# A change to a kernel

A Trainium2 kernel in raw Bass. Each change is traced through the code before it is run; then its result is given, and at the end why.

## The inputs

From the reference program:

~~~python
D_MODEL = 1024
BATCH = 1
SEQ = 1024
DEPTH = 2
GRID_W = 64
CTX_LEN = 256
EPS = 1e-6
NEG_INF = -1e30
HEAD_DIM = 64
N_Q_HEADS = (D_MODEL // 2) // HEAD_DIM
N_KV_HEADS = N_Q_HEADS // 4
Q_GROUP = N_Q_HEADS // N_KV_HEADS
WINDOW = 128
BLOCK = 128
ROPE_BASE = 10000.0
ATT_WIDTH = N_Q_HEADS * HEAD_DIM
KV_WIDTH = N_KV_HEADS * HEAD_DIM
GM_WIDTH = D_MODEL // 2
GM_GROUPS = 8
GM_GROUP_DIM = GM_WIDTH // GM_GROUPS
CHUNK = 128
Q_END = ATT_WIDTH
KV_END = Q_END + 2 * KV_WIDTH
IN_WIDTH = KV_END + 2 * GM_WIDTH
MIX_WIDTH = ATT_WIDTH + GM_WIDTH
POOL_SIZES = (2, 4, 8, 16)
POOL_GROUPS = len(POOL_SIZES)
POOL_GROUP_DIM = D_MODEL // POOL_GROUPS
D_FF_DENSE = 256 * ((8 * D_MODEL // 3 + 255) // 256)
N_EXPERTS = 8
TOP_K = 2
D_FF_EXPERT = 7 * D_MODEL // 2
N_EVEN = (DEPTH + 1) // 2
N_ODD = DEPTH // 2
kernel_name = "hybrid_window_gmlp_pool_moe_dit"
_drawn_inputs = setup_inputs
def setup_inputs(seed: int = 0) -> dict:
    key = jax.random.key(seed)
    ks = jax.random.split(key, 24)
    D = D_MODEL
    f32 = jnp.float32
    nrm = lambda k, shp, s: jax.random.normal(k, shp, f32) * s
    return {
        "x": nrm(ks[0], (BATCH, SEQ, D), 1.0),
        "c": nrm(ks[1], (BATCH, D), 1.0),
        "ctx": nrm(ks[2], (BATCH, CTX_LEN, D), 1.0),
        "c_ctx": nrm(ks[3], (D,), 1.0),
        "w_ada": nrm(ks[4], (DEPTH, D, 6 * D), D ** -0.5),
        "b_ada": nrm(ks[5], (DEPTH, 6 * D), 0.02),
        "w_in": nrm(ks[6], (N_EVEN, D, IN_WIDTH), D ** -0.5),
        "attn_sink": nrm(ks[7], (N_EVEN, N_Q_HEADS), 1.0),
        "gm_gain": 1.0 + nrm(ks[8], (N_EVEN, GM_WIDTH), 0.1),
        "gm_w_s": nrm(ks[9], (N_EVEN, GM_GROUPS, CHUNK, CHUNK), CHUNK ** -0.5),
        "gm_b_s": 1.0 + nrm(ks[10], (N_EVEN, GM_GROUPS, CHUNK), 0.1),
        "w_out": nrm(ks[11], (N_EVEN, MIX_WIDTH, D), MIX_WIDTH ** -0.5),
        "ffn_w_gate": nrm(ks[12], (N_EVEN, D, D_FF_DENSE), D ** -0.5),
        "ffn_w_up": nrm(ks[13], (N_EVEN, D, D_FF_DENSE), D ** -0.5),
        "ffn_w_down": nrm(ks[14], (N_EVEN, D_FF_DENSE, D), D_FF_DENSE ** -0.5),
        "pool_w": nrm(ks[15], (N_ODD, POOL_GROUPS, POOL_GROUP_DIM, POOL_GROUP_DIM), POOL_GROUP_DIM ** -0.5),
        "pool_scale": 1.0 + nrm(ks[16], (N_ODD, D), 0.1),
        "router_w": nrm(ks[17], (N_ODD, D, N_EXPERTS), D ** -0.5),
        "moe_w_gate": nrm(ks[18], (N_ODD, N_EXPERTS, D, D_FF_EXPERT), D ** -0.5),
        "moe_w_up": nrm(ks[19], (N_ODD, N_EXPERTS, D, D_FF_EXPERT), D ** -0.5),
        "moe_w_down": nrm(ks[20], (N_ODD, N_EXPERTS, D_FF_EXPERT, D), D_FF_EXPERT ** -0.5),
        "final_gain": 1.0 + nrm(ks[21], (D,), 0.1),
    }
def setup_inputs(seed=0):
    import zlib
    import numpy as np
    out = dict(_drawn_inputs(seed))
    spreads = {}
    factors = {'attn_sink': 31.127}
    for name, (base, spread) in spreads.items():
        noise = np.random.default_rng([zlib.crc32(name.encode()), seed]).standard_normal(out[name].shape)
        drawn = base * np.exp(spread * noise) if base else spread * noise
        out[name] = __import__('jax').numpy.asarray(drawn.astype(out[name].dtype))
    for name, factor in factors.items():
        out[name] = (out[name] * factor).astype(out[name].dtype)
    return out
~~~

## The kernel

This version passes the check below. Parts that the changes do not touch are left out, as marked.

~~~python
from contextlib import ExitStack
import numpy as np
import concourse.bass as bass
from concourse import mybir
P = 128
D = 1024
SEQ = 1024
CTX_LEN = 256
DEPTH = 2
GRID_W = 64
EPS = 1e-6
NEG_INF = -1e30
HEAD = 64
# ... lines 14 to 17 left out
GM_GROUPS = 8
# ... lines 19 to 23 left out
N_EXPERTS = 8
TOP_K = 2
REST_VECTORS = [(0, v) for v in range(2, 6)] + [(1, v) for v in range(6)]
KD = D // P
TX = SEQ // P
TC = CTX_LEN // P
CHUNK_FF = 256
FB = CHUNK_FF // P
TOKENS = 512
TILES_PASS = TOKENS // P
ROUND = 16
WIDTHS = (128, 144, 160) + tuple(range(256, TOKENS + 1, ROUND))
MAX_PASSES = N_EXPERTS + (TOP_K * SEQ - N_EXPERTS) // TOKENS
MAX_PASSES_PAD = 16
SLOT_TILES = MAX_PASSES * TILES_PASS
LISTED_TILES = SLOT_TILES + TILES_PASS
def constants():
    f = np.float32
    out = {"ident": np.eye(P, dtype=f), "ones": np.ones((P, P), f)}
    axis = HEAD // 2
# ... lines 44 to 61 left out
    out["count_up"] = np.arange(MAX_PASSES_PAD, dtype=f)
    out["lanes"] = np.arange(P, dtype=f)
# ... lines 64 to 69 stand in the diff
    used = []
    def clear():
        nc.clear_and_free_semaphores(used)
        nc.all_engine_barrier(sem_only=True)
    def sem(name):
        used.append(nc.alloc_semaphore(f"{phase}_{name}"))
        return used[-1]
    ctx.callback(clear)
    return sem
def modulation_phase(nc, mod, dram, keep):
    F, R = mybir.dt.float32, mybir.dt.float32r
    ACT, ALU = mybir.ActivationFunctionType, mybir.AluOpType
    ctx = ExitStack()
    with ctx:
        def sb(n, s, d=F):
            return ctx.enter_context(nc.sbuf_tensor(f"mod_{n}", s, d))
        def ps(n, s):
            bank = ctx.enter_context(nc.psum_tensor(f"mod_{n}_ps", [P, 512], F))
# ... lines 88 to 90 left out
        sem = phase_semaphores(nc, ctx, "mod")
# ... lines 92 to 100 left out
        sums = sb("sums", [P, TX + TC])
        mean = sb("mean", [P, TX + TC])
        root = sb("root", [P, TX + TC])
        rstd = sb("rstd", [P, TX + TC])
# ... lines 105 to 108 left out
        small_ld, x_ld = sem("small_ld"), [sem(f"x_ld{i}") for i in range(3)]
# ... lines 110 to 112 left out
        squared, rooted, dchain, normed = sem("squared"), sem("rooted"), sem("dchain"), sem("normed")
        turned, whole, rounded, split = sem("turned"), sem("whole"), sem("rounded"), sem("split")
        CHUNKS = 2 * D // 512
        GROUPS = [(0, 4, 0), (4, 4, 0), (TX, TC, 2)]
        block = ctx.enter_context(nc.Block())
# ... lines 118 to 130 left out
        def _(pool):
            x_tiles = mod["x"].rearrange("a (t p) d -> p (a t) d", p=P)
            pool.dma_start(x_sb[:, 0:4, :], x_tiles[:, 0:4, :]).then_inc(x_ld[0], 16)
            pool.dma_start(x_sb[:, 4:TX, :], x_tiles[:, 4:TX, :]).then_inc(x_ld[1], 16)
            pool.dma_start(x_sb[:, TX:TX + TC, :], mod["ctx"].rearrange("a (t p) d -> p (a t) d", p=P)).then_inc(x_ld[2], 16)
# ... lines 136 to 241 left out
    F, R = mybir.dt.float32, mybir.dt.float32r
# ... lines 243 to 245 left out
        def sb(n, s, d=F):
            return ctx.enter_context(nc.sbuf_tensor(f"proj_{n}", s, d))
# ... lines 248 to 252 left out
        sem = phase_semaphores(nc, ctx, "proj")
# ... lines 254 to 268 left out
        rounded, split, mm, turned, turned_out, ready, chain, squared = (
            sem(n) for n in ("rounded", "split", "mm", "turned", "turned_out", "ready", "chain", "squared"))
# ... lines 271 to 277 left out
        block = ctx.enter_context(nc.Block())
# ... lines 279 to 360 left out
            def link(ins):
                chain_n[0] += 1
                ins.then_inc(chain, 1)
                dve.wait_ge(chain, chain_n[0])
# ... lines 365 to 418 left out
        def _(pool):
            pool.wait_ge(turned_out, len(turns))
def attention_phase(nc, sink, w_ada, dram, keep):
    F, R = mybir.dt.float32, mybir.dt.float32r
    ACT, ALU, AX = mybir.ActivationFunctionType, mybir.AluOpType, mybir.AxisListType
    ctx = ExitStack()
    with ctx:
        def sb(n, s, d=F):
            return ctx.enter_context(nc.sbuf_tensor(f"att_{n}", s, d))
        def ps(n, s):
            return ctx.enter_context(nc.psum_tensor(f"att_{n}_ps", s, F))
        sem = phase_semaphores(nc, ctx, "att")
# ... lines 431 to 433 left out
        mask_r = sb("mask_r", [P, 3 * P], R)
# ... lines 435 to 442 stand in the diff
        sink_exp, sums, total, inverse = ([sb(f"{n}{i}", [P, 1]) for i in range(3)] for n in ("sink_exp", "sums", "total", "inverse"))
# ... lines 444 to 450 left out
        ld, made, scored, chain, minus_ok, exp_ok = (sem(n) for n in ("ld", "made", "scored", "chain", "minus", "exp"))
        turned, copied, valued, scaled, inverse_ok, written = (
            sem(n) for n in ("turned", "copied", "valued", "scaled", "inverse_ok", "written"))
# ... lines 454 to 457 left out
        block = ctx.enter_context(nc.Block())
        @block.sync
        def _(sp):
            sp.dma_start(prob[0][:, 0:3 * P], dram["mask"]).then_inc(ld, 16)
            sp.dma_start(sinks[:, :], sink[0, :].partition_broadcast(P)).then_inc(ld, 16)
            def load_mod(j):
                layer, vec = REST_VECTORS[j // 2]
                if j >= 2:
                    sp.wait_ge(summed, (j - 1) * KD // 2)
# ... lines 467 to 484 stand in the diff
                n, h = STEPS[s]
# ... lines 486 to 537 left out
            def link(ins):
                chain_n[0] += 1
                ins.then_inc(chain, 1)
                dve.wait_ge(chain, chain_n[0])
# ... lines 542 to 623 left out
    F = mybir.dt.float32
# ... lines 625 to 627 left out
        def sb(n, s):
            return ctx.enter_context(nc.sbuf_tensor(f"rest_{n}", s, F))
        sem = phase_semaphores(nc, ctx, "rest")
        rows = [i for i, (layer, vec) in enumerate(REST_VECTORS) if vec < 3 or (layer, vec) == (1, 5)]
        columns = [i for i, (layer, vec) in enumerate(REST_VECTORS) if vec >= 3]
# ... lines 633 to 638 left out
        ld, row_mm, row_out, col_mm, biased, stored = (
            sem(n) for n in ("ld", "row_mm", "row_out", "col_mm", "biased", "stored"))
# ... lines 641 to 644 left out
        block = ctx.enter_context(nc.Block())
# ... lines 646 to 678 left out
        def _(act):
            for b in range(BLOCKS):
                act.wait_ge(raw_ld[b % 2], 16 * (b // 2 + 1))
                act.activation(keep["w_out_hi"][:, b * KB:(b + 1) * KB, :], raw[b % 2][:, :, :], ACT.Copy).then_inc(rounded, 1)
# ... lines 683 to 703 left out
    F, R = mybir.dt.float32, mybir.dt.float32r
# ... lines 705 to 707 left out
        def sb(n, s, d=F):
            return ctx.enter_context(nc.sbuf_tensor(f"mix_{n}", s, d))
# ... lines 710 to 714 left out
        sem = phase_semaphores(nc, ctx, "mix")
# ... lines 716 to 718 left out
        bias = sb("bias", [P, GM_GROUPS])
        gain = sb("gain", [P, GM])
        mean, root, rstd = sb("mean", [P, TX]), sb("root", [P, TX]), sb("rstd", [P, TX])
# ... lines 722 to 733 left out
        y_ps = [ps(f"y{i}", [P, 512]) for i in range(4)]
        ld, x_ld = sem("ld"), [sem(f"x_ld{i}") for i in range(2)]
        w_turned, w_copied, chain, rooted, v_ok, mixed, gm_ok = (
            sem(n) for n in ("w_turned", "w_copied", "chain", "rooted", "v_ok", "mixed", "gm_ok"))
        turned, cat_rounded, cat_split, y_mm, y_read, x_ok, squared, s_mean, s_root, s_rstd, x_normed = (
            sem(n) for n in ("turned", "cat_rounded", "cat_split", "y_mm", "y_read", "x_ok", "squared", "s_mean", "s_root",
                             "s_rstd", "x_normed"))
        x_st = [sem(f"x_st{i}") for i in range(2)]
        mean_ok = sem("mean_ok")
# ... lines 743 to 745 left out
        block = ctx.enter_context(nc.Block())
        x_tiles = gm["x"].rearrange("a (t p) d -> (a t) p d", p=P)
        @block.sync
        def _(sp):
            sp.dma_start(w_s[:, :, :], gm["w_s"].rearrange("a g t s -> t (a g) s")).then_inc(ld, 16)
            sp.dma_start(bias[:, :], gm["b_s"].rearrange("a g t -> t (a g)")).then_inc(ld, 16)
            sp.dma_start(gain[:, :], gm["gain"][0, :].partition_broadcast(P)).then_inc(ld, 16)
            for t in range(TX):
                if t >= 2:
                    sp.wait_ge(x_ok, t - 1)
                sp.dma_start(x_in[t % 2][:, :], x_tiles[t]).then_inc(x_ld[t % 2], 16)
        @block.gpsimd
        def _(pool):
            for t in range(TX):
                pool.wait_ge(x_normed, t + 1)
                pool.dma_start(dram["x2"][t * P:(t + 1) * P, :], x_new[t % 2][:, :]).then_inc(x_st[t % 2], 16)
                pool.dma_start(dram["xn"][t * P:(t + 1) * P, :], x_norm[t % 2][:, :]).then_inc(x_st[t % 2], 16)
            for i in range(2):
                pool.wait_ge(x_st[i], 32 * (TX // 2))
# ... lines 765 to 837 left out
            def link(ins):
                chain_n[0] += 1
                ins.then_inc(chain, 1)
                dve.wait_ge(chain, chain_n[0])
# ... lines 842 to 874 left out
            def norm(t):
                dve.wait_ge(squared, t + 1)
                dve.tensor_scalar(smean[:, t:t + 1], ssum[:, t:t + 1], 1.0 / D, EPS, ALU.mult, ALU.add).then_inc(s_mean, 1)
                dve.wait_ge(s_root, t + 1)
                dve.reciprocal(srstd[:, t:t + 1], sroot[:, t:t + 1]).then_inc(s_rstd, 1)
# ... lines 880 to 890 left out
    F = mybir.dt.float32
# ... lines 892 to 894 left out
        def sb(n, s, d=F):
            return ctx.enter_context(nc.sbuf_tensor(f"pool_{n}", s, d))
# ... lines 897 to 901 left out
        sem = phase_semaphores(nc, ctx, "pool")
        G = len(POOL_SIZES)
        GD = D // G
        band, edge, weights, x_norm = (keep[n] for n in ("pool_band", "pool_edge", "pool_weights", "xn_rows"))
        shift, scale, gate, scales = (sb(n, [P, D]) for n in ("shift", "scale", "gate", "scales"))
# ... lines 907 to 913 left out
        sums, root, rstd = (sb(n, [P, 2 * TX]) for n in ("sums", "root", "rstd"))
        eps = sb("eps", [P, 1])
        diff_ps = [ps(f"diff{i}", [P, 512]) for i in range(2)]
        turn_ps = [ps(f"turn{i}", [P, 4, P]) for i in range(2)]
        y_ps = [ps(f"y{i}", [P, 512]) for i in range(4)]
        turned, turned_out = sem("turned"), sem("turned_out")
        mod_ld, out_ld, x_st = (sem(n) for n in ("mod_ld", "out_ld", "x_st"))
        x_ld = [sem(f"x_ld{t}") for t in range(TX)]
        squared, rooted, ready = ([sem(f"{n}{i}") for i in range(2)] for n in ("squared", "rooted", "ready"))
        chain, eps_ok, scaled_ok, h_ok, diffed, copied, y_mm, y_read, x_ok, normed = (
            sem(n) for n in ("chain", "eps_ok", "scaled_ok", "h_ok", "diffed", "copied", "y_mm", "y_read", "x_ok", "normed"))
        block = ctx.enter_context(nc.Block())
        @block.sync
        def _(sp):
            for t in range(TX):
                sp.dma_start(x[:, t, :], dram["x2"][t * P:(t + 1) * P, :]).then_inc(x_ld[t], 16)
                if t == 0:
                    for i, to in enumerate((shift, scale)):
                        sp.dma_start(to[:, :], dram["pool_mod"][i, :].partition_broadcast(P)).then_inc(mod_ld, 16)
            sp.dma_start(gate[:, :], dram["pool_mod"][2, :].partition_broadcast(P)).then_inc(out_ld, 16)
            sp.dma_start(scales[:, :], pool_scale[0, :].partition_broadcast(P)).then_inc(out_ld, 16)
        @block.gpsimd
        def _(pool):
            for t in range(TX):
                pool.wait_ge(normed, t + 1)
                pool.dma_start(dram["x3"][t * P:(t + 1) * P, :], x[:, t, :]).then_inc(x_st, 16)
                pool.dma_start(dram["xn"][t * P:(t + 1) * P, :], x_norm[:, t, :]).then_inc(x_st, 16)
            pool.wait_ge(x_st, 32 * TX)
# ... lines 942 to 1011 left out
            def norm(t):
                act.wait_ge(x_ok, t + 1)
                sum_squares(1, t)
                act.wait_ge(ready[1], t + 1)
                act.activation(x_norm[:, t, :], x[:, t, :], ACT.Copy, scale=rstd[:, TX + t:TX + t + 1]).then_inc(normed, 1)
# ... lines 1017 to 1033 left out
            def link(ins):
                chain_n[0] += 1
                ins.then_inc(chain, 1)
                dve.wait_ge(chain, chain_n[0])
            def norm(which, t):
                i = which * TX + t
                dve.wait_ge(rooted[which], t + 1)
                dve.reciprocal(rstd[:, i:i + 1], root[:, i:i + 1]).then_inc(ready[which], 1)
                dve.wait_ge(ready[which], t + 1)
# ... lines 1043 to 1071 left out
def routing_phase(nc, router_w, dram, keep):
    F, I = mybir.dt.float32, mybir.dt.int32
    ACT, ALU, AX = mybir.ActivationFunctionType, mybir.AluOpType, mybir.AxisListType
    ctx = ExitStack()
    with ctx:
        def sb(n, s, d=F):
            return ctx.enter_context(nc.sbuf_tensor(f"route_{n}", s, d))
        def ps(n, s):
            bank = ctx.enter_context(nc.psum_tensor(f"route_{n}_ps", [P, 512], F))
# ... lines 1081 to 1083 left out
        sem = phase_semaphores(nc, ctx, "route")
        E = N_EXPERTS
        router = sb("router", [P, KD, E])
        before = sb("before", [P, P])
# ... lines 1088 to 1107 left out
        slot_f = sb("slot_f", [P, TOP_K, TX])
# ... lines 1109 to 1111 left out
        M = MAX_PASSES_PAD
        started, ended, here, part, counts = (sb(n, [P, M, E]) for n in ("started", "ended", "here", "part", "counts"))
# ... lines 1114 to 1122 stand in the diff
        turn_ps = [ps(f"turn{i}", [P, TOKENS]) for i in range(3)]
        logit_t_ps = [ps(f"logit_t{g}", [P, TOKENS]) for g in range(2)]
        logit_ps = ps("logit", [P, TX, E])
# ... lines 1126 to 1134 stand in the diff
        def _(sp):
            sp.dma_start(router[:, :, :], router_w.rearrange("a (k p) e -> p (a k) e", p=P)).then_inc(router_ld, 16)
            for to, name in ((before[:, :], "before"), (ones[:, :], "ones"), (keep["tokens"][:, :], "tokens")):
                sp.dma_start(to, dram[name]).then_inc(ld, 16)
            sp.dma_start(expert_of[:, :], dram["count_up"][0:E].partition_broadcast(P)).then_inc(ld, 16)
# ... lines 1140 to 1145 stand in the diff
        def _(pe):
# ... lines 1147 to 1154 left out
            for g in range(2):
                for k in range(KD):
# ... lines 1157 to 1162 left out
                    m.then_inc(turned, 1)
# ... lines 1164 to 1166 left out
            for t in range(TX):
# ... lines 1168 to 1182 stand in the diff
            for i in range(2 * KD):
                k = i % KD
                act.wait_ge(turned, i + 1)
                act.activation(h[i][:, :], turn_ps[i % 3][:, :], ACT.Identity, scale=keep["moe_cols"][:, 0, k:k + 1],
                               bias=keep["moe_cols"][:, 1, k:k + 1]).then_inc(h_ok, 1)
            act.wait_ge(gap_ok, 1)
            act.activation(gap_exp[:, :], gap[:, :], ACT.Exp).then_inc(exp_ok, 1)
        @block.vector
        def _(dve):
            chain_n = [0]
            def link(ins):
                chain_n[0] += 1
                ins.then_inc(chain, 1)
                dve.wait_ge(chain, chain_n[0])
            def over_tiles(ap):
                return ap.unsqueeze(1).to_broadcast([P, TX, E])
            for g in range(2):
# ... lines 1200 to 1206 stand in the diff
                m = dve.max(best[:, t, :], logits[:, t, :])
# ... lines 1208 to 1221 left out
            dve.tensor_tensor(keep["weight"][:, 1, :], gap_exp[:, :], keep["weight"][:, 0, :], ALU.mult)
# ... lines 1223 to 1246 left out
            link(dve.scalar_tensor_tensor(slots[:, :, :], over_tiles(starts[:, :]), float(TOKENS), ranks[:, :, :],
                                          ALU.mult, ALU.add))
# ... lines 1249 to 1265 stand in the diff
            def by_expert(ap):
                return ap.unsqueeze(1).to_broadcast([P, M, E])
# ... lines 1268 to 1278 left out
            link(dve.tensor_tensor(above[:, :, :], count[:, :].unsqueeze(2).to_broadcast([P, M, len(WIDTHS)]),
                                   width_of[:, :].unsqueeze(1).to_broadcast([P, M, len(WIDTHS)]), ALU.is_gt))
            link(dve.reduce_sum(table_f[:, 1, :], above[:, :, :], AX.X))
# ... lines 1282 to 1288 stand in the diff
    ctx = ExitStack()
    with ctx:
        def sb(n, s, d=F):
            return ctx.enter_context(nc.sbuf_tensor(f"out_{n}", s, d))
# ... lines 1293 to 1306 stand in the diff
        def _(sp):
            sp.dma_start(gain[:, :], final_gain.partition_broadcast(P)).then_inc(ld, 16)
            for t in range(TX):
                sp.dma_start(x[:, t, :], dram["x3"][t * P:(t + 1) * P, :]).then_inc(x_ld[t], 16)
            rows = out.rearrange("a (t p) d -> (a t) p d", p=P)
            for t in range(TX):
                sp.wait_ge(done, t + 1)
# ... lines 1314 to 1347 stand in the diff
                if t >= 2:
# ... lines 1349 to 1361 stand in the diff
    gate_w, up_w, down_w = weights
    ctx = ExitStack()
    with ctx:
        def sb(n, s, d=F):
            return ctx.enter_context(nc.sbuf_tensor(f"{name}_{n}", s, d))
        def ps(n):
            return ctx.enter_context(nc.psum_tensor(f"{name}_{n}", [P, TOKENS], F))
# ... lines 1369 to 1371 left out
        sem = phase_semaphores(nc, ctx, name)
# ... lines 1373 to 1385 left out
        y_out = sb("y_out", [P, 2, D])
        g_ps = [ps(f"g{f}") for f in range(FB)]
        u_ps = [ps(f"u{f}") for f in range(FB)]
        y_ps = [ps(f"y{i}") for i in range(4)]
        x_ps = [g_ps[0], u_ps[0], g_ps[1], u_ps[1]]
        g_loaded, u_loaded, d_loaded = ([sem(f"{n}_ld{i}") for i in range(2)] for n in "gud")
        x_loaded, all_stored = (sem(n) for n in ("x_ld", "all_st"))
        aside_ld = sem("aside_ld") if aside else None
        y_stored = [sem(f"y_st{i}") for i in range(2)]
# ... lines 1395 to 1399 left out
        y_done, y_added, y_turned, y_left, y_right = (sem(n) for n in ("y_mm", "y_add", "y_t2", "y_l", "y_r"))
        gate_loaded = sem("gate_ld") if table is not None else None
        gate_all = y_t[:, 0:2, :].rearrange("p a b -> p (a b)")
        def few(width):
            return table is not None and width == P
        S0 = 0 if table is None else 16
# ... lines 1406 to 1411 stand in the diff
            if table is None:
# ... lines 1413 to 1507 left out
        def _(pool):
            pool.sem_inc(x_turned, X0)
            def fetch(p):
                pool.wait_ge(x_turned, p * KD + X0)
                for t in range(TILES_PASS):
                    rows_of(pool, p, t, x_rows[:, t, :]).then_inc(x_loaded, 16)
            def add_result(p):
                for t in range(TILES_PASS):
# ... lines 1516 to 1527 stand in the diff
            each_pass(pool, one_pass)
            if aside:
                pool.wait_ge(aside_ld, 16 * len(aside))
# ... lines 1531 to 1672 left out
        @block.scalar
# ... lines 1674 to 1682 stand in the diff
                act.activation(hi[par][:, :, :], raw[par][:, :, :], ACT.Copy).then_inc(rounded, 1)
# ... lines 1684 to 1726 left out
            def pass_of_few(p):
# ... lines 1728 to 1739 left out
                    step(c, parity(p, c), c < C - 1)
# ... lines 1741 to 1750 stand in the diff
                    return
                if table is not None:
                    act.sem_inc(gate_loaded, 16)
# ... lines 1754 to 1768 left out
                for t in range(TILES_PASS):
# ... lines 1770 to 1785 stand in the diff
            round_u(0, 0, 0)
# ... lines 1787 to 1790 left out
            for i in range(2):
                act.wait_ge(y_stored[i], ran * (TILES_PASS // 2) * 16 + S0)
            act.sem_inc(all_stored, 1)
# ... lines 1794 to 1799 stand in the diff
                dve.sem_inc(y_added, A0)
            dve.sem_inc(g_split, W0)
            dve.sem_inc(u_split, W0)
            dve.sem_inc(d_split, W0)
            dve.sem_inc(h_whole, H0)
# ... lines 1805 to 1866 left out
            def pass_of_few(p):
# ... lines 1868 to 1881 left out
                dve.wait_ge(gate_loaded, (p + 1) * 16)
# ... lines 1883 to 1889 stand in the diff
            def one_pass(p, width, narrow):
# ... lines 1891 to 1893 left out
                cols = 2 * width if narrow else width
# ... lines 1895 to 1939 left out
                else:
                    dve.wait_ge(y_added, (p + 1) * C * KD + A0)
                    dve.sem_inc(y_whole, 1)
                tiles = -(-width // P)
# ... lines 1944 to 1950 stand in the diff
                rest_u(0, 0, 0)
# ... lines 1952 to 1956 left out
            each_width(dve, "dve", one_pass)
# ... lines 1958 to 1965 stand in the diff
        outer.enter_context(nc.allow_non_contiguous_dma(reason="small vectors and tables, one number to a partition"))
        def sb(stack, n, s, d=F):
            return stack.enter_context(nc.sbuf_tensor(n, s, d))
        keep = {
            "ident": sb(outer, "ident", [P, P]),
# ... lines 1971 to 1984 stand in the diff
            keep["c_silu"] = left.enter_context(nc.sbuf_tensor("c_silu", [P, 2, KD], F))
            with right:
# ... lines 1987 to 1996 left out
                keep["gate0"] = left.enter_context(nc.sbuf_tensor("gate0", [P, D], F))
                keep["att"] = left.enter_context(nc.sbuf_tensor("att", [P, Q_HEADS // 2, SEQ], F))
                with nc.sbuf_tensor("mod_sum", [P, len(REST_VECTORS), D], F) as keep["mod_sum"]:
# ... lines 2000 to 2005 left out
        def tile_rows(y):
            return lambda p, t: y[bass.ds((p * TILES_PASS + t) * P, P), :]
# ... lines 2008 to 2011 left out
        with pooling:
            for name, shape in (("pool_band", [P, groups, 3, P]), ("pool_edge", [P, groups, 2, P]),
                                ("pool_weights", [P, groups, wide // P, wide])):
                keep[name] = sb(pooling, name, shape)
# ... lines 2016 to 2022 stand in the diff
            pool_phase(nc, a["pool_scale"], keep["ident"], dram, keep)
            routing_phase(nc, a["router_w"], dram, keep)
        def slot_tile(pool, p, t, to):
            pool.tensor_copy(keep["token_now"][:, t:t + 1], keep["token_of"][:, bass.ds(p * TILES_PASS + t, 1)]).then_inc(picked, 1)
# ... lines 2027 to 2035 stand in the diff
        "moe_w_gate", "moe_w_up", "moe_w_down", "final_gain"]
# ... lines 2037 to 2043 left out
        return nc.dram_tensor(name, a.shape, mybir.dt.from_np(a.dtype), kind="ExternalInput").ap()
    for name in _INS:
        aps[name] = declare(f"in_{name}", np.ascontiguousarray(inputs[name]))
    for name, table in constants().items():
# ... lines 2048 to 2052 left out
~~~

## The check

Each version is built for the chip and then run in the instruction-level simulator with its race detector on. The run must end, and the outputs must be finite and agree with the reference within bounds. A version can fail by a data race, a semaphore race, a deadlock, NaN or inf, wrong values, a read of memory that it has not written, or a refusal by the build. The simulator fills memory that was never written with NaN and refuses most reads of bytes that still belong to an earlier tile.

## Change 1, to the kernel above

~~~diff
--- before.py
+++ after.py
@@ -64,6 +64,7 @@
     out["tile_starts"] = np.arange(LISTED_TILES + 1, dtype=f) * f(P)
     out["width_starts"] = np.array((0,) + WIDTHS[:-1], f)
     out["half_starts"] = (np.arange(TOKENS // ROUND) * 2 * ROUND).astype(f)
+    out["spare_starts"] = (SEQ + np.arange(LISTED_TILES) % TILES_PASS * P).astype(f)
     out["tokens"] = (np.arange(TX)[None, :] * P + np.arange(P)[:, None]).astype(np.int32)
     return {name: np.ascontiguousarray(a) for name, a in out.items()}
 def phase_semaphores(nc, ctx, phase):
@@ -435,8 +436,6 @@
         ident_r = sb("ident_r", [P, P], R)
         w_mod = [sb(f"w_mod{i}", [P, KD // 2, D]) for i in range(2)]
         w_mod_ld, summed = [sem(f"w_mod_ld{i}") for i in range(2)], sem("summed")
-        zeros = sb("zeros", [P, D // 2])
-        zeroed, cleared = sem("zeroed"), sem("cleared")
         sinks = sb("sinks", [P, Q_HEADS])
         top = sb("top", [P, Q_HEADS])
         minus = [sb(f"minus{i}", [P, Q_HEADS]) for i in range(2)]
@@ -467,18 +466,8 @@
                 rows = slice(j % 2 * D // 2, (j % 2 + 1) * D // 2)
                 sp.dma_start(w_mod[j % 2][:, :, :], w_ada[layer, rows, vec * D:(vec + 1) * D].rearrange("(k p) f -> p k f", p=P))\
                   .then_inc(w_mod_ld[j % 2], 16)
-            sp.wait_ge(zeroed, 1)
-            rows = dram["y"].rearrange("(a p c) (s d) -> a p (c s) d", p=P, c=TILES_PASS, s=2)
-            for i in range(max(len(REST_VECTORS), MAX_PASSES)):
-                if i < len(REST_VECTORS):
-                    load_mod(2 * i)
-                    load_mod(2 * i + 1)
-                if i < MAX_PASSES:
-                    sp.dma_start(rows[i], zeros[:, :].unsqueeze(1).to_broadcast([P, 2 * TILES_PASS, D // 2])).then_inc(cleared, 16)
-            sp.wait_ge(cleared, 16 * MAX_PASSES)
-        @block.gpsimd
-        def _(pool):
-            pool.memset(zeros[:, :], 0.0).then_inc(zeroed, 1)
+            for j in range(2 * len(REST_VECTORS)):
+                load_mod(j)
         @block.tensor
         def _(pe):
             def score(s):
@@ -1114,9 +1103,12 @@
         count, above, table_f = sb("count", [P, M]), sb("above", [P, M, len(WIDTHS)]), sb("table_f", [P, 2, M])
         width_of = sb("width_of", [P, len(WIDTHS)])
         half_of, halves = sb("half_of", [P, TOKENS // ROUND]), sb("halves", [P, E, TOKENS // ROUND])
+        spare_starts = sb("spare_starts", [P, LISTED_TILES])
         lanes, tile_starts = sb("lanes", [P, P]), sb("tile_starts", [P, LISTED_TILES + 1])
         from_tile = sb("from_tile", [P, TOP_K * TX, LISTED_TILES + 1])
-        in_tile = sb("in_tile", [P, TOP_K * TX, LISTED_TILES])
+        hot = sb("hot", [P, TOP_K * TX, LISTED_TILES])
+        in_tile = sb("in_tile", [P, TOP_K * TX, 2, LISTED_TILES])
+        above_lane = sb("above_lane", [P, TOP_K * TX])
         on_lane = sb("on_lane", [P, TOP_K * TX, P])
         tile_no, lane_no = sb("tile_no", [P, TOP_K * TX]), sb("lane_no", [P, TOP_K * TX])
         token_f = sb("token_f", [P, TX])
@@ -1126,9 +1118,9 @@
         rank_ps = ps("rank", [P, TX * E])
         total_ps = ps("total", [P, TX * E])
         list_ps = turn_ps[0]
-        ld, turned, h_ok, logit_mm, chain, exp_ok, either_ok, ranked, slots_ok, placed, listed = (
+        ld, turned, h_ok, logit_mm, chain, exp_ok, either_ok, ranked, placed, listed = (
             sem(n) for n in ("ld", "turned", "h_ok", "logit_mm", "chain", "exp_ok", "either_ok", "ranked",
-                             "slots_ok", "placed", "listed"))
+                             "placed", "listed"))
         gap_ok, logit_t_mm, logit_t_out, router_ld = (sem(n) for n in ("gap_ok", "logit_t_mm", "logit_t_out", "router_ld"))
         block = ctx.enter_context(nc.Block())
         @block.sync
@@ -1140,6 +1132,7 @@
             sp.dma_start(pass_of[:, :], dram["count_up"][0:M].partition_broadcast(P)).then_inc(ld, 16)
             sp.dma_start(width_of[:, :], dram["width_starts"].partition_broadcast(P)).then_inc(ld, 16)
             sp.dma_start(half_of[:, :], dram["half_starts"].partition_broadcast(P)).then_inc(ld, 16)
+            sp.dma_start(spare_starts[:, :], dram["spare_starts"].partition_broadcast(P)).then_inc(ld, 16)
             sp.dma_start(lanes[:, :], dram["lanes"].partition_broadcast(P)).then_inc(ld, 16)
             sp.dma_start(tile_starts[:, :], dram["tile_starts"].partition_broadcast(P)).then_inc(ld, 16)
         @block.tensor
@@ -1168,15 +1161,15 @@
                 pe.wait_ge(logit_t_out, t // 4 + 1)
                 m = pe.transpose(logit_ps[:, t, :], logits_t[:, t * P:(t + 1) * P], keep["ident"][0:E, 0:E])
             m.then_inc(logit_mm, 1)
-            pe.wait_ge(ld, 16 * 9)
+            pe.wait_ge(ld, 16 * 10)
             pe.wait_ge(either_ok, 1)
             flat = either[:, :, :].rearrange("p t e -> p (t e)")
             pe.matmul(rank_ps[:, :], before[:, :], flat, start=True, stop=True)
             pe.matmul(total_ps[:, :], ones[:, :], flat, start=True, stop=True).then_inc(ranked, 1)
             pe.wait_ge(placed, 1)
             for m in range(TOP_K * TX):
-                last = pe.matmul(list_ps[:, 0:LISTED_TILES], on_lane[:, m, :], in_tile[:, m, :], start=(m == 0),
-                                 stop=(m == TOP_K * TX - 1))
+                last = pe.matmul(list_ps[:, 0:2 * LISTED_TILES], on_lane[:, m, :],
+                                 in_tile[:, m, :, :].rearrange("p a l -> p (a l)"), start=(m == 0), stop=(m == TOP_K * TX - 1))
             last.then_inc(listed, 1)
         @block.scalar
         def _(act):
@@ -1200,7 +1193,7 @@
                 dve.wait_ge(logit_t_mm, g + 1)
                 dve.tensor_copy(logits_t[:, g * TOKENS:(g + 1) * TOKENS], logit_t_ps[g][0:E, :]).then_inc(logit_t_out, 1)
             dve.wait_ge(logit_mm, 1)
-            dve.wait_ge(ld, 16 * 9)
+            dve.wait_ge(ld, 16 * 10)
             dve.tensor_copy(token_f[:, :], keep["tokens"][:, :])
             link(dve.tensor_copy(logits[:, :, :], logit_ps[:, :, :]))
             for t in range(TX):
@@ -1249,17 +1242,21 @@
             for i in range(TOP_K):
                 link(dve.tensor_tensor(picked[:, :, :], slots[:, :, :], chosen[i][:, :, :], ALU.mult))
                 link(dve.reduce_sum(slot_f[:, i, :], picked[:, :, :], AX.X))
-            dve.tensor_copy(keep["slot"][:, :, :], slot_f[:, :, :]).then_inc(slots_ok, 1)
             M2, L = TOP_K * TX, LISTED_TILES
             slot_row = slot_f[:, :, :].rearrange("p i t -> p (i t)")
             link(dve.tensor_tensor(from_tile[:, :, :], slot_row.unsqueeze(2).to_broadcast([P, M2, L + 1]),
                                    tile_starts[:, :].unsqueeze(1).to_broadcast([P, M2, L + 1]), ALU.is_ge))
-            dve.tensor_tensor(in_tile[:, :, :], from_tile[:, :, 0:L], from_tile[:, :, 1:L + 1], ALU.subtract)
+            dve.tensor_tensor(hot[:, :, :], from_tile[:, :, 0:L], from_tile[:, :, 1:L + 1], ALU.subtract)
             link(dve.reduce_sum(tile_no[:, :], from_tile[:, :, 1:L + 1], AX.X))
             link(dve.scalar_tensor_tensor(lane_no[:, :], tile_no[:, :], float(-P), slot_row, ALU.mult, ALU.add))
-            for i in range(TOP_K):
-                dve.tensor_tensor(in_tile[:, i * TX:(i + 1) * TX, :], in_tile[:, i * TX:(i + 1) * TX, :],
-                                  token_f[:, :].unsqueeze(2).to_broadcast([P, TX, L]), ALU.mult)
+            dve.tensor_tensor(in_tile[:, :, 1, :], hot[:, :, :],
+                              keep["weight"][:, :, :].rearrange("p i t -> p (i t)").unsqueeze(2).to_broadcast([P, M2, L]), ALU.mult)
+            link(dve.tensor_tensor(above_lane[:, :].rearrange("p (i t) -> p i t", i=TOP_K),
+                                   token_f[:, :].unsqueeze(1).to_broadcast([P, TOP_K, TX]),
+                                   lane_no[:, :].rearrange("p (i t) -> p i t", i=TOP_K), ALU.subtract))
+            link(dve.tensor_tensor(in_tile[:, :, 0, :], above_lane[:, :].unsqueeze(2).to_broadcast([P, M2, L]),
+                                   spare_starts[:, :].unsqueeze(1).to_broadcast([P, M2, L]), ALU.subtract))
+            dve.tensor_tensor(in_tile[:, :, 0, :], in_tile[:, :, 0, :], hot[:, :, :], ALU.mult)
             dve.tensor_tensor(on_lane[:, :, :], lane_no[:, :].unsqueeze(2).to_broadcast([P, M2, P]),
                               lanes[:, :].unsqueeze(1).to_broadcast([P, M2, P]), ALU.is_equal).then_inc(placed, 1)
             by_pass = pass_of[:, :].unsqueeze(2).to_broadcast([P, M, E])
@@ -1282,7 +1279,9 @@
             link(dve.tensor_copy(table_f[:, 0, M - 1:M], ends[:, E - 1:E]))
             dve.tensor_copy(keep["table"][:, :, :], table_f[0:1, :, :])
             dve.wait_ge(listed, 1)
-            dve.tensor_copy(keep["token_of"][:, :], list_ps[:, 0:LISTED_TILES])
+            dve.scalar_tensor_tensor(keep["token_of"][:, :], list_ps[:, 0:LISTED_TILES], token_f[:, 0:1], spare_starts[:, :],
+                                     ALU.add, ALU.add)
+            dve.tensor_copy(keep["weight_of"][:, :], list_ps[:, LISTED_TILES:2 * LISTED_TILES])
 def output_phase(nc, final_gain, dram, keep, out):
     F = mybir.dt.float32
     ACT, ALU = mybir.ActivationFunctionType, mybir.AluOpType
@@ -1293,14 +1292,12 @@
         sem = phase_semaphores(nc, ctx, "out")
         gain = sb("gain", [P, D])
         x = sb("x", [P, TX, D])
-        y = sb("y", [P, TX, TOP_K, D])
         square = sb("square", [P, D])
         result = [sb(f"result{i}", [P, D]) for i in range(2)]
-        sums, mean, root, rstd = (sb(n, [P, TX]) for n in ("sums", "mean", "root", "rstd"))
-        ld, x_ok, squared, mean_ok, rooted, ready, done, chain = (
-            sem(n) for n in ("ld", "x_ok", "squared", "mean_ok", "rooted", "ready", "done", "chain"))
+        sums, root, rstd = (sb(n, [P, TX]) for n in ("sums", "root", "rstd"))
+        eps = sb("eps", [P, 1])
+        ld, eps_ok, squared, rooted, ready, done = (sem(n) for n in ("ld", "eps_ok", "squared", "rooted", "ready", "done"))
         x_ld = [sem(f"x_ld{t}") for t in range(TX)]
-        y_ld = [sem(f"y_ld{t}") for t in range(TX)]
         stored = [sem(f"stored{i}") for i in range(2)]
         block = ctx.enter_context(nc.Block())
         @block.sync
@@ -1314,34 +1311,21 @@
                 sp.dma_start(rows[t], result[t % 2][:, :]).then_inc(stored[t % 2], 16)
             for i in range(2):
                 sp.wait_ge(stored[i], 16 * (TX // 2))
-        @block.gpsimd
-        def _(pool):
-            for t in range(TX):
-                for i in range(TOP_K):
-                    pool.indirect_dma_start(y[:, t, i, :], None, dram["y"],
-                                            bass.IndirectOffsetOnAxis(ap=keep["slot"][:, i, t:t + 1], axis=0)).then_inc(y_ld[t], 16)
         @block.scalar
         def _(act):
+            act.wait_ge(eps_ok, 1)
             for t in range(TX):
-                act.wait_ge(x_ok, t + 1)
+                act.wait_ge(x_ld[t], 16)
                 if t:
                     act.wait_ge(squared, t)
                 act.activation(square[:, :], x[:, t, :], ACT.Square, accum_out=sums[:, t:t + 1]).then_inc(squared, 1)
-                act.wait_ge(mean_ok, t + 1)
-                act.activation(root[:, t:t + 1], mean[:, t:t + 1], ACT.Sqrt).then_inc(rooted, 1)
+                act.wait_ge(squared, t + 1)
+                act.activation(root[:, t:t + 1], sums[:, t:t + 1], ACT.Sqrt, scale=1.0 / D, bias=eps[:, 0:1]).then_inc(rooted, 1)
         @block.vector
         def _(dve):
-            def add(t):
-                dve.wait_ge(x_ld[t], 16)
-                dve.wait_ge(y_ld[t], 16 * TOP_K)
-                for i in range(TOP_K):
-                    dve.scalar_tensor_tensor(x[:, t, :], y[:, t, i, :], keep["weight"][:, i, t:t + 1], x[:, t, :],
-                                             ALU.mult, ALU.add).then_inc(chain if i == 0 else x_ok, 1)
-                    if i == 0:
-                        dve.wait_ge(chain, t + 1)
-            def norm(t):
-                dve.wait_ge(squared, t + 1)
-                dve.tensor_scalar(mean[:, t:t + 1], sums[:, t:t + 1], 1.0 / D, EPS, ALU.mult, ALU.add).then_inc(mean_ok, 1)
+            dve.memset(eps[:, :], EPS).then_inc(eps_ok, 1)
+            dve.wait_ge(ld, 16)
+            for t in range(TX):
                 dve.wait_ge(rooted, t + 1)
                 dve.reciprocal(rstd[:, t:t + 1], root[:, t:t + 1]).then_inc(ready, 1)
                 dve.wait_ge(ready, t + 1)
@@ -1349,13 +1333,7 @@
                     dve.wait_ge(stored[t % 2], 16 * (t // 2))
                 dve.scalar_tensor_tensor(result[t % 2][:, :], x[:, t, :], rstd[:, t:t + 1], gain[:, :], ALU.mult, ALU.mult)\
                    .then_inc(done, 1)
-            add(0)
-            dve.wait_ge(ld, 16)
-            for t in range(TX):
-                if t + 1 < TX:
-                    add(t + 1)
-                norm(t)
-def expert_mlp_phase(nc, name, shape, weights, columns, ident, rows_of, y_rows, table, aside=None, gate_row=None):
+def expert_mlp_phase(nc, name, shape, weights, columns, ident, rows_of, y_rows, table, aside=None, gate_row=None, results=None):
     F, R = mybir.dt.float32, mybir.dt.float32r
     ACT, ALU, AX = mybir.ActivationFunctionType, mybir.AluOpType, mybir.AxisListType
     passes, C = shape
@@ -1406,6 +1384,10 @@
         def wait_stored(eng, p, t):
             if table is not None or 2 * p + t // 2:
                 eng.wait_ge(y_stored[t % 2], (p * (TILES_PASS // 2) + t // 2) * 16 + S0)
+        weighed = sem("weighed") if table is not None else None
+        scattered = sem("scattered") if table is not None else None
+        def weight_at(t):
+            return 1.0 if table is None else results.weight_now[:, t:t + 1]
         W0, U0, X0, H0, Y0, A0, T0, O0 = 1, 2 * FB, KD, FB, 2 * KD, 4, KD, TILES_PASS
         block = ctx.enter_context(nc.Block())
         def each_pass(eng, body):
@@ -1516,12 +1498,31 @@
                     pool.wait_ge(y_left, p * TILES_PASS + t + 1 + O0)
                     pool.wait_ge(y_right, p * TILES_PASS + t + 1 + O0)
                     pool.dma_start(y_rows(p, t), y_out[:, t % 2, :], accum_op=ALU.add).then_inc(y_stored[t % 2], 16)
+            def scatter_result(p):
+                for i in range(2):
+                    pool.wait_ge(y_stored[i], (p * (TILES_PASS // 2) + 1) * 16)
+                for t in range(TILES_PASS):
+                    pool.wait_ge(y_left, p * TILES_PASS + t + 1 + O0)
+                    pool.wait_ge(y_right, p * TILES_PASS + t + 1 + O0)
+                    pool.sem_inc(scattered, 1)
+                    results.add(pool, t, y_out[:, t % 2, :]).then_inc(y_stored[t % 2], 16)
             def one_pass(p):
+                if table is not None:
+                    results.name_rows(pool, p).then_inc(weighed, 1)
+                    pool.wait_ge(weighed, p + 1)
                 if has_next(p):
                     fetch(p + 1)
                 if table is None:
                     add_result(p)
-            fetch(0)
+                else:
+                    scatter_result(p)
+            if table is not None:
+                fetch(0)
+                for i, rows in enumerate(results.spare_rows):
+                    pool.wait_ge(y_added, A0)
+                    pool.dma_start(rows.rearrange("(c p) d -> p c d", p=P), y_out[:, :, :]).then_inc(y_stored[i], 16)
+            else:
+                fetch(0)
             if aside:
                 for to, rows in aside:
                     pool.dma_start(to, rows).then_inc(aside_ld, 16)
@@ -1674,9 +1675,6 @@
         def _(act):
             act.sem_inc(silu_done, H0)
             act.sem_inc(y_left, O0)
-            if table is not None:
-                for i in range(2):
-                    act.sem_inc(y_stored[i], 16)
             def round_up(n, par, raw, hi, loaded, rounded, freed, count):
                 act.wait_ge(freed, count)
                 act.wait_ge(loaded[par], (n - par) * 8 + 16)
@@ -1741,10 +1739,6 @@
                 ready_tokens(p + 1)
                 act.wait_ge(y_right, (p + 1) * TILES_PASS + O0)
                 act.sem_inc(y_left, TILES_PASS)
-                act.dma_start(y_rows(p, 0), y_out[:, 0, :]).then_inc(y_stored[0], 16)
-                for t in range(1, TILES_PASS):
-                    act.wait_ge(y_stored[t % 2], (p * (TILES_PASS // 2) + t // 2 + 1) * 16)
-                    act.sem_inc(y_stored[t % 2], 16)
             def one_pass(p, width, narrow):
                 if few(width):
                     pass_of_few(p)
@@ -1770,16 +1764,10 @@
                     if t < tiles:
                         act.wait_ge(y_turned, p * KD + 2 * t + 1 + T0)
                         wait_stored(act, p, t)
-                        act.activation(y_out[:, t % 2, 0:D // 2], y_ps[2 * t % 4][:, :], ACT.Copy)\
+                        if table is not None:
+                            act.wait_ge(weighed, p + 1)
+                        act.activation(y_out[:, t % 2, 0:D // 2], y_ps[2 * t % 4][:, :], ACT.Copy, scale=weight_at(t))\
                            .then_inc(y_left, TILES_PASS - tiles + 1 if t == tiles - 1 else 1)
-                        if table is None:
-                            continue
-                        act.wait_ge(y_left, p * TILES_PASS + t + 1 + O0)
-                        act.wait_ge(y_right, p * TILES_PASS + t + 1 + O0)
-                        act.dma_start(y_rows(p, t), y_out[:, t % 2, :]).then_inc(y_stored[t % 2], 16)
-                    else:
-                        act.wait_ge(y_stored[t % 2], (p * (TILES_PASS // 2) + t // 2 + 1) * 16)
-                        act.sem_inc(y_stored[t % 2], 16)
             if table is None:
                 ready_tokens(0)
             round_g(0, 0, 0)
@@ -1794,6 +1782,7 @@
         @block.vector
         def _(dve):
             if table is not None:
+                dve.memset(y_out[:, :, :], 0.0)
                 dve.memset(y_t[:, :, :], 0.0).then_inc(y_added, A0)
                 dve.wait_ge(y_added, A0)
             else:
@@ -1883,7 +1872,9 @@
                 dve.wait_ge(y_stored[0], (p * (TILES_PASS // 2) + 1) * 16)
                 for half in range(2):
                     cols = slice(half * 512, (half + 1) * 512)
-                    last = dve.tensor_tensor(y_out[:, 0, cols], y_ps[half][:, :], gate_all[:, cols], ALU.mult)
+                    dve.wait_ge(weighed, p + 1)
+                    last = dve.scalar_tensor_tensor(y_out[:, 0, cols], y_ps[half][:, :], weight_at(0), gate_all[:, cols],
+                                                    ALU.mult, ALU.mult)
                 last.then_inc(y_right, TILES_PASS)
                 dve.sem_inc(y_added, C * KD)
                 dve.sem_inc(y_whole, 1)
@@ -1944,7 +1935,9 @@
                 for t in range(tiles):
                     dve.wait_ge(y_turned, p * KD + 2 * t + 2 + T0)
                     wait_stored(dve, p, t)
-                    dve.tensor_copy(y_out[:, t % 2, D // 2:D], y_ps[(2 * t + 1) % 4][:, :])\
+                    if table is not None:
+                        dve.wait_ge(weighed, p + 1)
+                    dve.tensor_scalar(y_out[:, t % 2, D // 2:D], y_ps[(2 * t + 1) % 4][:, :], weight_at(t), None, ALU.mult)\
                        .then_inc(y_right, TILES_PASS - tiles + 1 if t == tiles - 1 else 1)
             if table is not None:
                 rest_g(0, 0, 0)
@@ -1958,8 +1951,8 @@
 def backbone(nc, a, tables, out):
     F, R, I = mybir.dt.float32, mybir.dt.float32r, mybir.dt.int32
     dram = dict(tables)
-    for name, shape, dtype in (("pool_mod", [4, D], F), ("x2", [SEQ, D], F), ("x3", [SEQ, D], F), ("xn", [SEQ, D], F),
-                               ("y", [SLOT_TILES * P, D], F)):
+    for name, shape, dtype in (("pool_mod", [4, D], F), ("x2", [SEQ, D], F), ("x3", [SEQ + TOKENS, D], F),
+                               ("xn", [SEQ + TOKENS, D], F)):
         dram[name] = nc.dram_tensor(f"scratch_{name}", shape, dtype).ap()
     outer = ExitStack()
     with outer:
@@ -1971,14 +1964,17 @@
             "ffn_cols": sb(outer, "ffn_cols", [P, 3, KD]),
             "moe_cols": sb(outer, "moe_cols", [P, 3, KD]),
             "weight": sb(outer, "weight", [P, TOP_K, TX]),
-            "slot": sb(outer, "slot", [P, TOP_K, TX], I),
             "token_of": sb(outer, "token_of", [P, LISTED_TILES], I),
+            "weight_of": sb(outer, "weight_of", [P, LISTED_TILES]),
+            "row_now": sb(outer, "row_now", [P, TILES_PASS], I),
+            "weight_now": sb(outer, "weight_now", [P, TILES_PASS]),
             "token_now": sb(outer, "token_now", [P, TILES_PASS], I),
             "tokens": sb(outer, "tokens", [P, TX], I),
             "table": sb(outer, "table", [1, 2, MAX_PASSES_PAD], I),
         }
         picked = outer.enter_context(nc.semaphore("picked"))
         gathered = outer.enter_context(nc.semaphore("gathered"))
+        named = outer.enter_context(nc.semaphore("named"))
         right, right_short, left, tokens_side = ExitStack(), ExitStack(), ExitStack(), ExitStack()
         with left:
             keep["attn_cols"] = left.enter_context(nc.sbuf_tensor("attn_cols", [P, 4, KD], F))
@@ -2016,7 +2012,9 @@
             tables_aside = (
                 (keep["pool_band"][:, :, :, :], dram["band"].rearrange("g e s t -> s g e t")),
                 (keep["pool_edge"][:, :, :, :], dram["edge"].rearrange("g e s t -> s g e t")),
-                (keep["pool_weights"][:, :, :, :], a["pool_w"].rearrange("a g (c p) d -> p (a g) c d", p=P)))
+                (keep["pool_weights"][:, :, :, :], a["pool_w"].rearrange("a g (c p) d -> p (a g) c d", p=P)),
+                *((dram["xn"][SEQ + i * P:SEQ + (i + 1) * P, :].rearrange("p (k q) -> p k q", q=P),
+                   keep["ident"][:, :].unsqueeze(1).to_broadcast([P, KD, P])) for i in range(TILES_PASS)))
             expert_mlp_phase(nc, "ffn", (SEQ // TOKENS, FF_DENSE // CHUNK_FF), (a["ffn_w_gate"], a["ffn_w_up"], a["ffn_w_down"]),
                              keep["ffn_cols"], keep["ident"], token_tile, tile_rows(dram["x2"]), None, tables_aside)
             keep["xn_rows"] = sb(pooling, "xn_rows", [P, TX, D])
@@ -2027,9 +2025,22 @@
             pool.wait_ge(picked, p * TILES_PASS + t + 1)
             pool.sem_inc(gathered, 1)
             return pool.indirect_dma_start(to, None, dram["xn"], bass.IndirectOffsetOnAxis(ap=keep["token_now"][:, t:t + 1], axis=0))
+        class results:
+            weight_now = keep["weight_now"]
+            spare_rows = [dram["x3"][SEQ + i * TOKENS // 2:SEQ + (i + 1) * TOKENS // 2, :] for i in range(2)]
+            @staticmethod
+            def name_rows(pool, p):
+                here = bass.ds(p * TILES_PASS, TILES_PASS)
+                pool.tensor_copy(keep["row_now"][:, :], keep["token_of"][:, here]).then_inc(named, 1)
+                pool.wait_ge(named, p + 1)
+                return pool.tensor_copy(keep["weight_now"][:, :], keep["weight_of"][:, here])
+            @staticmethod
+            def add(pool, t, rows):
+                return pool.indirect_dma_start(dram["x3"], bass.IndirectOffsetOnAxis(ap=keep["row_now"][:, t:t + 1], axis=0),
+                                               rows, None, compute_op=mybir.AluOpType.add)
         experts = tuple(w.rearrange("a e r c -> (a e) r c") for w in (a["moe_w_gate"], a["moe_w_up"], a["moe_w_down"]))
         expert_mlp_phase(nc, "moe", (MAX_PASSES, FF_EXPERT // CHUNK_FF), experts, keep["moe_cols"], keep["ident"], slot_tile,
-                         tile_rows(dram["y"]), keep["table"], None, dram["pool_mod"][3, :])
+                         None, keep["table"], None, dram["pool_mod"][3, :], results)
         output_phase(nc, a["final_gain"], dram, keep, out)
 _INS = ["x", "c", "ctx", "c_ctx", "w_ada", "b_ada", "w_in", "attn_sink", "gm_gain", "gm_w_s", "gm_b_s", "w_out",
         "ffn_w_gate", "ffn_w_up", "ffn_w_down", "pool_w", "pool_scale", "router_w",
~~~

### Trace

1. The diff, hunk by hunk.
- `constants`: adds `spare_starts`, `SEQ + l % 4 * 128`, for 48 listed tiles.
- Attention: drops `zeros`, `zeroed`, `cleared`, the memset of zeros and the clearing of `dram["y"]`; `load_mod` runs for j = 0..19.
- Routing: adds `spare_starts`, `hot`, `above_lane`; `in_tile` gets two planes; `ld` count 9 to 10; `slots_ok` and `keep["slot"]` go; the list matmul has 96 columns; `token_of` and `weight_of` are written.
- Output: drops the gather of `y`, adds `eps`, and uses `Sqrt` with scale and bias.
- Expert phase: `weighed`, `scattered`, `weight_at`, `scatter_result`, two spare DMAs out of `y_out`; the ACT stores and ACT presets of `y_stored` go; a `y_out` memset is added; the evacuations are scaled by weight.
- `backbone`: `x3` and `xn` grow to 1536 rows, `y` goes; `row_now`, `weight_now`, `weight_of`, `named` and class `results` are added; `tables_aside` gets four more copies.

2. Constants and shapes. `MAX_PASSES` = 8 + 2040 // 512 = 11, `SLOT_TILES` = 44, `LISTED_TILES` = 48. The matmul output is 96 fp32 columns of a 512-column bank, so it fits. `m == 0` starts the one group and `m == 15` stops it. The `ld` count: `before`, `ones`, `tokens`, `expert_of`, `pass_of`, `width_of`, `half_of`, `spare_starts`, `lanes`, `tile_starts` are ten loads, which matches `16 * 10`.

3. Is the token arithmetic right? For a used slot on lane p in tile l, plane 0 holds `token - lane - spare[l]`. The final `scalar_tensor_tensor` adds `token_f[:, 0:1]` = p and `spare[l]`, giving the token. For an unused slot the sum is 0 and the result is `p + 1024 + (l % 4) * 128`, at most 1535. All are whole numbers below 2^24. `hot` is written before `link(reduce_sum)`, a later DVE instruction whose increment is awaited, so its later reads are safe. The in-place multiply by `hot` follows a linked write. `on_lane` is written last and carries `placed`; the earlier DVE writes precede it in the same queue. The `keep["weight"]` read comes long after its write, with links between. This closes.

4. Are unused rows readable? The gather for an unused slot reads `xn` rows 1024..1535. `tables_aside` writes them: i = 0..3, each 128 rows of 8 × 128 from `ident`, shapes [128, 8, 128] on both sides. `pool.wait_ge(aside_ld, 16 * len(aside))` covers all seven copies at their full total. The `x3` spare rows are written by the two spare DMAs before scatter: `scatter_result(0)` waits for both `y_stored[i]` at 16. Real `x3` rows come from the pooling phase, which waits `x_st` at 32 * TX. This closes.

5. Can accumulates meet on one row? A pass is one expert, so a token appears once in it; spare rows differ by `l % 4` and by lane. Between passes, `pool.wait_ge(y_stored[i], (p * 2 + 1) * 16)` asks for 16, 48, 80, ..., 336 for p = 0, 1, 2, ..., 10. At p = 1, 48 is the preset 16 plus two scatters. All earlier scatters have then landed. By actual row numbers this closes; how the detector bounds an indirect destination is not printed.

6. Waits on `y_stored` with two scatters in flight. With tiles = 2, t = 0 and t = 2 both add to `y_stored[0]`, but nothing waits for the intermediate value; the next wait is the full total of the pass. With tiles = 4, the write for t = 2 waits `(2p + 1) * 16 + 16`, and scatter 2 comes only after that write. Every such wait needs all increments issued so far, so there is no semaphore race.

7. Can it deadlock? `fetch(p + 1)` waits `x_turned` at `(p + 1) * 8 + 8`, which the turning of pass p gives. `weighed` reaches p + 1 at the head of pool's pass p, after scatter p - 1 is issued. ACT and DVE need `weighed` and the earlier stores only. No cycle appears in the printed lines.

8. Operand legality. `ACT.Copy` with a [128, 1] scale out of PSUM, `tensor_scalar` with a pointer scalar, and `scalar_tensor_tensor` with one PSUM and one SBUF tensor input are all allowed. The accumulating DMA is issued from gpsimd, where the Trainium skill's page "DMA: Bandwidth & Descriptors" places accumulation.

9. `y_out` at the start. DVE memsets `y_out`, then `y_t` with `.then_inc(y_added, A0)`; pool waits `y_added` at 4. So both spare DMAs read initialised data. Each one reads the whole `y_out[:, :, :]`: 256 rows are `(c p)` with c = 2. DMA 0 increments `y_stored[0]`, DMA 1 increments `y_stored[1]`. Question: what holds the first writer of `y_out[:, 0, :]` until both reads are finished?

10. The pass 0, t = 0 writers. ACT does `wait_stored(act, 0, 0)`, which is `y_stored[0] >= 0 + S0 = 16`, then `act.wait_ge(weighed, 1)`, then writes `y_out[:, 0, 0:512]`. DVE does the same for the right half. The few path waits `y_stored[0] >= 16` and `weighed`. None waits on `y_stored[1]`. `weighed` is incremented by `name_rows`, which pool runs after issuing the spare DMAs; pool has waited for neither of them. `y_turned` follows the matmuls and `y_mm`, and no printed line ties these to `y_stored[1]`. The same DMA page of the Trainium skill says that completion is not FIFO per issuing engine and that only the full count shows that a DMA's data has landed. So no printed line orders DMA 1's read of `y_out[:, 0, :]` before the t = 0 write.

11. The mirror case: for t = 1, ACT and DVE wait `y_stored[1] >= 16` and have already waited `y_stored[0] >= 16` in program order, so both reads are behind them. The possible hole is only slot 0, where the removed ACT presets used to involve no read of `y_out`. In time, DMA 1 moves 1 MiB very early and the first write follows a whole expert's matmuls, so values would hardly suffer.

12. `row_now`. Scatter p names its rows by `keep["row_now"][:, t:t + 1]`. After issuing t = 3, pool enters pass p + 1 and `name_rows` at once does `pool.tensor_copy(keep["row_now"][:, :], ...)`. The waits on `y_stored` come later, in `scatter_result(p + 1)`. No completion wait orders scatter p's index read before this overwrite. The Trainium skill's GPSIMD page warns that consecutive Pool instructions are no barrier between the Q7 cores, and the DMA page says a pair of them generates the descriptors. By contrast `token_now` is rewritten after `x_turned`, which implies that the old gathers landed. `weight_now` is safe: its pass p readers finish before `y_left` and `y_right` let scatter 3 go. So `row_now` is a second unordered pair, although when the index read ends is not stated.

13. Output phase. `eps` is ordered by `eps_ok`, `sums` by `squared`, `root` by `rooted`. `x` is loaded after ACT's final waits on `y_stored` at the full `ran * 32 + 16`. `sem_inc(scattered, 1)` has no waiter and is harmless. This closes.

14. Weighing. Arithmetic, initialisation, counts and legality hold. The fault met first is the second spare DMA's read of `y_out[:, 0, :]` against the first pass's write, absent from the semaphore order on every schedule; the `row_now` overwrite after pass 0 comes second. The forecast is a data race; the doubt is whether the detector reports an access that is long finished in simulated time.

Verdict before the run: it fails with a data race (chance of passing: 27 in 100).

### Result

The version failed with a data race.

~~~text
RaceCondition: Single-core race (core 0)
WRITE(row_now) without proper synchronization with prior op READ(row_now) that updates moe_y_st0 to 32, but this WRITE only waited on moe_y_st0 >= 16 since its last clear or decrement (235 increments before that are not counted).
Prior Instruction I-10127 :  PL DMACopy out=[dt.float32@scratch_x3_set:[[1024, 1536], [1, 1024]]] in=[dt.float32@moe_y_out_set:[[2048, 128], [1, 1024]], dt.int32@row_now_set:[[4, 128], [1, 1]], R[Pool_last_index_10125]] queue=qPoolDynamic mode=Copy oob_is_err=True cce_op=AluOpType.add single_packet=False ant_dge_precooked=False  update:S[moe_y_st0]+=16
Current Instruction I-10043 :  PL TensorCopy out=[dt.int32@row_now_set:[[4, 128], [1, 4]]] in=[dt.int32@token_of_set:R[Pool_tmp_10048][[48, 128], [1, 4]]]  update:S[named]++1
~~~

## Trying a fix

Step 12 found this: `name_rows` (I-10043, WRITE) overwrites `row_now` while scatter I-10127 (READ), which raises `moe_y_st0` to 32, was unawaited; the WRITE had only >= 16. Moving the `y_stored` waits before `name_rows` orders it, and through `weighed` also covers step 10's `y_out` pair.

~~~diff
--- before.py
+++ after.py
@@ -1500,6 +1500,4 @@
                     pool.dma_start(y_rows(p, t), y_out[:, t % 2, :], accum_op=ALU.add).then_inc(y_stored[t % 2], 16)
             def scatter_result(p):
-                for i in range(2):
-                    pool.wait_ge(y_stored[i], (p * (TILES_PASS // 2) + 1) * 16)
                 for t in range(TILES_PASS):
                     pool.wait_ge(y_left, p * TILES_PASS + t + 1 + O0)
@@ -1509,4 +1507,6 @@
             def one_pass(p):
                 if table is not None:
+                    for i in range(2):
+                        pool.wait_ge(y_stored[i], (p * (TILES_PASS // 2) + 1) * 16)
                     results.name_rows(pool, p).then_inc(weighed, 1)
                     pool.wait_ge(weighed, p + 1)
~~~

Before pass 1 the waits ask both `y_stored` semaphores for 48, so all four scatters have read `row_now`. At pass 0 they ask for 16, so `weighed` follows both spare reads of `y_out`. The counts do not change, and the scatters awaited were issued earlier, so no cycle arises. The remaining risk is a second fault behind this one: overlapping ranges in `x3`, or a value error that this race stopped from showing. Chance of passing: 77 in 100.

The patched version passed the check.

The run confirms that both `y_stored` waits, placed before `name_rows`, satisfy the check; it was not run on a chip. The patch cures the fault. It gives up an overlap: `name_rows` and `fetch(p + 1)` now follow the landing of the previous pass's scatters. Whether step 10's `y_out` pair was a fault is not proven by this run, since the same moved waits cover it.

## Why change 1 failed

The rule that decides the case comes from the message: the index operand of an indirect DMA counts as read until the engine that overwrites it is ordered after that DMA's increment. The waits in `scatter_result` came after `name_rows`, too late for it.

Before the change there was no `row_now`: ACT stored each tile by plain DMA to `y_rows(p, t)`, so those stores had no index buffer to protect.

Chip harm is left open: the GPSIMD page lets a core start the next Pool instruction once its own share is done, but the runs here do not show when the index read ends on a chip.

The trace in hindsight. Step 12 reached the reported pair, but step 14 ranked it second and put another cause first.

- Step 14: "The fault met first is the second spare DMA's read" is false; the report names `row_now`.
- Step 12: "No completion wait orders scatter p's index read" is too wide. With three or four tiles, the t = 2 write waits `y_stored[0]` at `(2p + 2) * 16`, and `y_left` passes that to Pool, so scatter 0 is ordered. The reported pair therefore likely had at most two tiles.

The `y_out` pair of step 10 was not reported, although the pass 0 write to `y_out[:, 0, :]` comes before the reported overwrite of `row_now`. It rests partly on left-out lines, and step 14's "absent from the semaphore order on every schedule" is not supported. In the patched version both `y_stored` reach 16 before `weighed`.

Step 5's doubt about bounds did not matter to the check: the message prints the whole tensor as the destination, yet the patched version passed with no wait put between the scatters of a pass.

To carry over. When an indirect DMA takes its row numbers from a reused SBUF buffer, check that the next write of that buffer is ordered, directly or through another engine's wait, after the full count of every DMA still using it, not only that the data buffers are protected.
